# A change to a kernel

A Trainium2 kernel in Tile. Each change is traced through the code before it is run; then its result is given, and at the end why.

## The inputs

From the reference program:

~~~python
D_MODEL = 1024
BATCH = 1
SEQ = 512
DEPTH = 2
HEAD_DIM = 64
A_HEADS = 4
A_CONFIGS = ((128, 1), (512, 4), (2048, 16))
A_ROPE_DIMS = HEAD_DIM // 4
ROPE_THETA = 500000.0
B_Q_HEADS = 8
B_KV_HEADS = 2
B_AXIAL_THETA = 10000.0
C_HEADS = 4
C_ROWS_MAX = 8
C_COLS = 16
GRID_W = 64
Q_BLOCK = 128
D_FF = 4 * D_MODEL
A_WIDTH = A_HEADS * HEAD_DIM
B_Q_WIDTH = B_Q_HEADS * HEAD_DIM
B_KV_WIDTH = B_KV_HEADS * HEAD_DIM
C_WIDTH = C_HEADS * HEAD_DIM
N_BRANCHES = 3
QKV_COLS = 3 * A_WIDTH + B_Q_WIDTH + 2 * B_KV_WIDTH + 3 * C_WIDTH
IN_COLS = QKV_COLS + N_BRANCHES * D_MODEL
DEEPNORM_ALPHA = (2 * DEPTH) ** 0.25
DEEPNORM_BETA = (8 * DEPTH) ** -0.25
LN_EPS = 1e-5
RMS_EPS = 1e-6
NEG_INF = -1e30
kernel_name = "hybrid_dilated_axial_neighbourhood_encoder"
_drawn_inputs = setup_inputs
def setup_inputs(seed: int = 0) -> dict:
    key = jax.random.key(seed)
    ks = jax.random.split(key, 16)
    f32 = jnp.float32
    def normal(k, shape, scale):
        return jax.random.normal(k, shape, f32) * scale
    x = normal(ks[0], (BATCH, SEQ, D_MODEL), 1.0)
    w_in = normal(ks[1], (DEPTH, D_MODEL, IN_COLS), D_MODEL ** -0.5)
    b_gate = normal(ks[2], (DEPTH, N_BRANCHES * D_MODEL), 0.02)
    q_norm_b = 1.0 + normal(ks[3], (DEPTH, HEAD_DIM), 0.02)
    k_norm_b = 1.0 + normal(ks[4], (DEPTH, HEAD_DIM), 0.02)
    rpb_c = normal(ks[5], (DEPTH, C_HEADS, 2 * C_ROWS_MAX - 1, 2 * C_COLS - 1), 0.1)
    w_branch_a = normal(ks[6], (DEPTH, A_WIDTH, D_MODEL), A_WIDTH ** -0.5 * DEEPNORM_BETA)
    w_branch_b = normal(ks[7], (DEPTH, B_Q_WIDTH, D_MODEL), B_Q_WIDTH ** -0.5 * DEEPNORM_BETA)
    w_branch_c = normal(ks[8], (DEPTH, C_WIDTH, D_MODEL), C_WIDTH ** -0.5 * DEEPNORM_BETA)
    w_out = normal(ks[9], (DEPTH, D_MODEL, D_MODEL), D_MODEL ** -0.5 * DEEPNORM_BETA)
    ln1_g = 1.0 + normal(ks[10], (DEPTH, D_MODEL), 0.02)
    ln1_b = normal(ks[11], (DEPTH, D_MODEL), 0.02)
    w_up = normal(ks[12], (DEPTH, D_MODEL, D_FF), D_MODEL ** -0.5)
    w_down = normal(ks[13], (DEPTH, D_FF, D_MODEL), D_FF ** -0.5 * DEEPNORM_BETA)
    ln2_g = 1.0 + normal(ks[14], (DEPTH, D_MODEL), 0.02)
    ln2_b = normal(ks[15], (DEPTH, D_MODEL), 0.02)
    return {"x": x, "w_in": w_in, "b_gate": b_gate, "q_norm_b": q_norm_b,
            "k_norm_b": k_norm_b, "rpb_c": rpb_c, "w_branch_a": w_branch_a,
            "w_branch_b": w_branch_b, "w_branch_c": w_branch_c, "w_out": w_out,
            "ln1_g": ln1_g, "ln1_b": ln1_b, "w_up": w_up, "w_down": w_down,
            "ln2_g": ln2_g, "ln2_b": ln2_b}
def setup_inputs(seed=0):
    import zlib
    import numpy as np
    out = dict(_drawn_inputs(seed))
    spreads = {}
    factors = {'b_gate': 8.0, 'q_norm_b': 8.0, 'k_norm_b': 8.0, 'rpb_c': 8.0, 'w_branch_b': 2.82}
    for name, (base, spread) in spreads.items():
        noise = np.random.default_rng([zlib.crc32(name.encode()), seed]).standard_normal(out[name].shape)
        drawn = base * np.exp(spread * noise) if base else spread * noise
        out[name] = __import__('jax').numpy.asarray(drawn.astype(out[name].dtype))
    for name, factor in factors.items():
        out[name] = (out[name] * factor).astype(out[name].dtype)
    return out
~~~

## The kernel

This version passes the check below. Parts that the changes do not touch are left out, as marked.

~~~python
from collections import deque
from contextlib import ExitStack, nullcontext
import numpy as np
import concourse.bass as bass
import concourse.tile as tile
from concourse import mybir
from concourse._compat import with_exitstack
from concourse.masks import make_identity
F32 = mybir.dt.float32
F32R = mybir.dt.float32r
AF = mybir.ActivationFunctionType
ALU = mybir.AluOpType
AX = mybir.AxisListType
P = 128
L = 2
S = 512
D = 1024
FF = 4096
KB = D // P
TB = S // P
HD = 64
GRID_W = 64
ROWS = S // GRID_W
CC = 16
RAWS = 2
AHEAD = 4
FIRST = [1, 1, 0, 0, 0, 0]
SQ = 32
NEG = -1e30
ALPHA = (2 * L) ** 0.25
LN_EPS = 1e-5
RMS_EPS = 1e-6
SCALE = HD ** -0.5
A_CONFIGS = ((128, 1), (512, 4), (2048, 16))
C_KEYS = {0: (0, 2), 1: (0, 3), 2: (1, 4), 3: (2, 4)}
C_OFF = {0: 0, 1: 256, 2: 640, 3: 1024}
C_WID = 1280
LINE = 16
class Split:
    def __init__(self, hi, lo):
        self.hi, self.lo = hi, lo
    def __getitem__(self, i):
        return Split(self.hi[i], self.lo[i])
    def map(self, f):
        return Split(f(self.hi), f(self.lo))
class Work:
    def __init__(self):
        self.queue = deque()
        self.owed = 0.0
    def add(self, *generators):
        self.queue.extend(generators)
    def step(self):
        try:
            return next(self.queue[0])
        except StopIteration:
            self.queue.popleft()
            return 0
    def pump(self, cost):
        self.owed += cost
        while self.queue and self.owed > 0:
            c = self.step()
            if c is None:
                break
            self.owed -= c
        self.owed = min(self.owed, 0.0)
    def finish(self, generator):
        while generator in self.queue:
            if self.step() is None:
                raise RuntimeError("blocked")
    def flush(self):
        while self.queue:
            if self.step() is None:
                raise RuntimeError("blocked")
class Chores:
    def __init__(self):
        self.queue = []
        self.turn = 0
    def add(self, generator):
        self.queue.append([generator, 0])
    def step(self, waits):
        for c in self.queue:
            if waits and c[1] > self.turn:
                continue
            try:
                n = next(c[0])
            except StopIteration:
                self.queue.remove(c)
                return True
            if n is not None:
                c[1] = self.turn + n
                return True
        return False
    def pump(self):
        self.turn += 1
        self.step(True)
        if len(self.queue) > 2:
            self.step(True)
    def flush(self):
        while self.queue:
            if not self.step(False):
                raise RuntimeError("blocked")
@with_exitstack
def encoder(ctx: ExitStack, tc: tile.TileContext, x, x_t, w_qkv, w_c, w_gate, b_gate, qn, kn, rpb,
            w_ba, w_bb, w_bc, w_out, ln1_g, ln1_b, w_up, w_down, ln2_g, ln2_b,
            mask_a, rope_a, rope_b, out):
    nc = tc.nc
    const = ctx.enter_context(tc.tile_pool(name="const", bufs=1))
    wts = ctx.enter_context(tc.tile_pool(name="wts", bufs=1))
    glob = ctx.enter_context(tc.tile_pool(name="glob", bufs=1))
    dram = ctx.enter_context(tc.tile_pool(name="dram", bufs=1, space=bass.MemoryType.DRAM))
    edge = ctx.enter_context(tc.tile_pool(name="edge", bufs=1, side="right"))
    edge.tile([P, LINE // 2], F32, name="edge")
    psum = ctx.enter_context(tc.tile_pool(name="psum", bufs=1, space=bass.MemoryType.PSUM))
    GROUPS = {"pss": (0, 2), "psk": (2, 5), "psc": (2, 5), None: (5, 8)}
    turns = {}
    ordered = [False]
    def bank(name):
        group = GROUPS.get(name, GROUPS[None]) if ordered[0] else (0, 8)
        n = turns.get(group, 0)
        turns[group] = n + 1
        return psum.tile([P, 512], F32, tag=f"ps{group[0] + n % (group[1] - group[0])}", name=name)
    soon = []
    def later(f):
        if ordered[0]:
            soon.append(f)
        else:
            f()
    def catch_up():
        todo = soon[:]
        soon.clear()
        for f in todo:
            f()
    def f32(ap):
        return ap.bitcast(F32)
    ident = const.tile([P, P], F32, name="ident")
    make_identity(nc, ident)
    nhalf = const.tile([P, 16], F32, name="nhalf")
    nc.vector.memset(nhalf, -0.5)
    def mm3(ps, lhs, rhs, start, stop):
        nc.tensor.matmul(ps, lhs.hi, rhs.hi, start=start, stop=False)
        nc.tensor.matmul(ps, lhs.hi, rhs.lo, start=False, stop=False)
        nc.tensor.matmul(ps, lhs.lo, rhs.hi, start=False, stop=stop)
    extra = [None]
    def cuts(i):
        return [slice(0, 512), slice(512, 1024)] if i < 2 else [slice(None)]
    class Stream:
        def __init__(self):
            self.todo, self.issued, self.ready = deque(), deque(), deque()
            self.used = [0, 0]
            self.turn, self.burst = 0, 1
            self.lead = False
            self.split_count = self.issue_count = 0
        def plan(self, srcs, more=None):
            more = more or [0] * len(srcs)
            self.todo.extend(zip(srcs, more))
        def split(self):
            raw, more, _ = self.issued.popleft()
            pool = extra[0] if more else wts
            self.used[more] += 1
            hi = pool.tile([P, 1024], F32R, tag="whi", name="whi", bufs=AHEAD)
            lo = pool.tile([P, 1024], F32R, tag="wlo", name="wlo", bufs=AHEAD)
            for s in cuts(self.split_count):
                nc.scalar.activation(hi[:, s], raw[:, s], AF.Copy)
                nc.vector.tensor_tensor(lo[:, s], raw[:, s], f32(hi[:, s]), op=ALU.subtract)
            self.split_count += 1
            w = Split(hi, lo)
            w.more = more
            self.ready.append(w)
        def issue(self):
            while self.todo and len(self.issued) < RAWS:
                src, more = self.todo.popleft()
                raw = wts.tile([P, 1024], F32, tag="raw", name="raw", bufs=RAWS)
                for s in cuts(self.issue_count):
                    nc.sync.dma_start(raw[:, s], src[:, s])
                self.issue_count += 1
                self.issued.append((raw, more, self.turn))
        def advance(self):
            self.turn += 1
            n = self.burst
            if self.lead:
                self.issue()
            while n and self.issued and self.issued[0][2] < self.turn:
                more = self.issued[0][1]
                if self.used[more] == AHEAD:
                    break
                self.split()
                n -= 1
            if not self.lead:
                self.issue()
        def take(self, k):
            if not self.ready and soon:
                catch_up()
            if not self.ready:
                self.issue()
                self.split()
            w = self.ready.popleft()
            later(self.advance)
            v = w.map(lambda t: t.rearrange("p (k n) -> p k n", k=k))
            v.more = w.more
            return v
        def free(self, w):
            self.used[w.more] -= 1
    stream = Stream()
    def split_psum(dst, ps, scale=None):
        if scale is None:
            nc.scalar.activation(dst.hi, ps, AF.Copy)
            nc.vector.tensor_tensor(dst.lo, ps, f32(dst.hi), op=ALU.subtract)
        else:
            nc.scalar.activation(dst.hi, ps, AF.Copy, scale=scale)
            nc.vector.scalar_tensor_tensor(dst.lo, ps, scale, f32(dst.hi), op0=ALU.mult, op1=ALU.subtract)
    xT = Split(glob.tile([P, TB, KB, P], F32R, name="xTh"), glob.tile([P, TB, KB, P], F32R, name="xTl"))
    def transpose_in(tb, row):
        for g in range(2):
            ps = bank("pst")
            for j in range(4):
                k = 4 * g + j
                nc.tensor.transpose(ps[:, j * P:(j + 1) * P], row[:, k * P:(k + 1) * P], ident)
            split_psum(xT[:, tb, 4 * g:4 * g + 4], ps.rearrange("p (a b) -> p a b", a=4))
    def load_x(pool, src):
        xs = []
        for tb in range(TB):
            t = pool.tile([P, D], F32, tag=f"x{tb}", name="x")
            nc.sync.dma_start(t, src[tb * P:(tb + 1) * P, :])
            xs.append(t)
        return xs
    def add_stats(pool, z, ps, n, scale, st):
        s = slice(n * 512, (n + 1) * 512)
        nc.vector.scalar_tensor_tensor(z[:, s], z[:, s], scale, ps, op0=ALU.mult, op1=ALU.add)
        if st is not None:
            nc.vector.bn_stats(st[:, n], z[:, s])
    def layer_norm(pool, z, st, gb, after=None):
        mv = pool.tile([P, LINE], F32, tag="mv", name="mv", bufs=4)[:, :2]
        nc.vector.bn_aggr(mv, st.rearrange("p a b -> p (a b)"))
        ve = pool.tile([P, LINE], F32, tag="ve", name="ve", bufs=4)[:, :2]
# ... lines 235 to 241 left out
    def stats_tile(pool):
        return pool.tile([P, LINE], F32, tag="st", name="st", bufs=4)[:, :12].rearrange("p (a b) -> p a b", a=2)
    def load_gb(pool, g, b):
        t = pool.tile([P, 2, D], F32, tag="gb", name="gb", bufs=1)
        for i, v in enumerate((g, b)):
            nc.sync.dma_start(t[:, i], bass.AP(tensor=v.tensor, offset=v.offset, ap=[[0, P], [1, D]]))
        return t
    ropea = const.tile([P, 2, TB, 16], F32, name="ropea")
    ropeb = const.tile([P, 2, TB, HD], F32, name="ropeb")
    def by_columns(t):
        return t.rearrange("p (r q c) -> p q r c", r=ROWS, q=TB, c=CC)
    def blocks(t):
        return t.rearrange("p (q r c) -> p q r c", r=ROWS, q=TB, c=CC)
    def as_is(t):
        return t
    def attention(l, keep, qk, open_heads):
        work = Work()
        V, raws = {}, {}
        flags = set()
        chores = Chores()
        def value_tile():
            return pool.tile([P, TB, 2, 2 * HD], F32R, tag="v", name="v", bufs=3)
        def put_value(v, ps):
            split_psum(Split(v[..., :HD], v[..., HD:]), ps)
        def raw_tile(name, n):
            raws[name] = qk.tile([P, TB, n], F32, tag="rw", name="rw", bufs=1)
        def project(n, evac, cost, before=None, order=None):
            per = 1024 // n
            nw = KB // per
            w, ps = [], {}
            order = order or [(tb, i) for tb in range(TB) for i in range(nw)]
            for tb, i in order:
                if before:
                    before(tb, i)
                while len(w) <= i:
                    w.append(stream.take(per))
                if i == 0:
                    ps[tb] = bank("psq")[:, :n]
                for j in range(per):
                    k = i * per + j
                    mm3(ps[tb], xT[:, tb, k], w[i][:, j], k == 0, k == KB - 1)
                    yield cost
                if tb == TB - 1:
                    stream.free(w[i])
                if i == nw - 1:
                    later(lambda tb=tb: evac(tb, ps[tb]))
        def a_qk(tb, ps):
# ... lines 289 to 293 left out
            t1 = qk.tile([P, 8, 16], F32, tag="ra1", name="ra1", bufs=1)
            t2 = qk.tile([P, 8, 16], F32, tag="ra2", name="ra2", bufs=1)
# ... lines 296 to 300 left out
            nc.vector.tensor_tensor(t2[:, :, 8:16], v[:, :, 0:8], s1, op=ALU.mult)
            nc.vector.tensor_tensor(x1, t1, t2, op=ALU.add)
        def a_v(tb, ps):
            if tb == 0:
                V["a"] = [value_tile(), value_tile()]
            for i in range(2):
                put_value(V["a"][i][:, tb], ps[:, i * P:(i + 1) * P].rearrange("p (h d) -> p h d", d=HD))
        def b_kv(tb, ps):
            if tb == 0:
                assert "a1" in flags
                raw_tile("b", 640)
                V["b"] = value_tile()
            nc.scalar.activation(raws["b"][:, tb, 512:], ps[:, :P], AF.Copy)
            put_value(V["b"][:, tb], ps[:, P:].rearrange("p (h d) -> p h d", d=HD))
        def b_q(tb, ps):
            nc.scalar.activation(raws["b"][:, tb, :512], ps, AF.Copy)
            chores.add(norm_rotate(tb))
        rotated = [0]
        def norm_rotate(tb):
            while rotated[0] < tb:
                yield None
            raw = raws["b"][:, tb]
            r = raw.rearrange("p (h d) -> p h d", d=HD)
            sq = pool.tile([P, 10, HD], F32, tag="sq", name="sq", bufs=2)
            nc.scalar.activation(sq, r, AF.Square)
            cs = pool.tile([P, 2, 2, HD], F32, tag="cs", name="cs", bufs=1)
            nc.vector.tensor_tensor(cs, gqk, ropeb[:, :, tb][:, None].to_broadcast([P, 2, 2, HD]), op=ALU.mult)
            yield 1
            ss = pool.tile([P, 2, LINE], F32, tag="ss", name="ss", bufs=2)[:, :, :10]
            nc.vector.tensor_reduce(ss[:, 0], sq, axis=AX.X, op=ALU.add)
            nc.vector.tensor_scalar(ss[:, 0], ss[:, 0], 1.0 / HD, RMS_EPS, op0=ALU.mult, op1=ALU.add)
            nc.gpsimd.tensor_tensor(ss[:, 1], ss[:, 0], nhalf[:, :10], op=ALU.pow)
            yield 2
            nc.vector.tensor_tensor(r, r, ss[:, 1][:, :, None].to_broadcast([P, 10, HD]), op=ALU.mult)
            t2 = pool.tile([P, 10, HD], F32, tag="sq", name="t2", bufs=2)
            spans = ((0, 8), (8, 10))
            for i, (h0, h1) in enumerate(spans):
                r4, t4 = (t[:, h0:h1].rearrange("p h (a b d) -> p h a b d", a=2, b=2) for t in (r, t2))
                sin = cs[:, i, 1].rearrange("p (a b d) -> p a b d", a=2, b=2)
                for b in range(2):
                    nc.gpsimd.tensor_tensor(t4[:, :, :, b], r4[:, :, :, 1 - b],
                                            sin[:, None, :, b].to_broadcast([P, h1 - h0, 2, 16]), op=ALU.mult)
            yield 2
            for i, (h0, h1) in enumerate(spans):
                nc.vector.tensor_tensor(r[:, h0:h1], r[:, h0:h1],
                                        cs[:, i, 0][:, None, :].to_broadcast([P, h1 - h0, HD]), op=ALU.mult)
            nc.vector.tensor_tensor(r, r, t2, op=ALU.add)
            rotated[0] += 1
            if tb == TB - 1:
                flags.add("b")
        def wide(out, name):
            w = stream.take(KB)
            ps = bank(name)
            out.append(ps)
            for k in range(KB):
                mm3(ps, w[:, k], xT[:, :, k], k == 0, k == KB - 1)
                yield 1
            stream.free(w)
        c_rows = {}
        def c_project(m):
            got = []
            yield from wide(got, "psr")
            c_rows[m] = keep.tile([P, S], F32, tag="t", name="ct", bufs=2)
            later(lambda: nc.scalar.activation(blocks(c_rows[m]), by_columns(got[0]), AF.Copy))
        def c_values(m):
            while m == 0 and "a" not in flags or m == 1 and ("a", 1) not in oT:
                yield None
            V["c", m] = value_tile()
            ps = bank("psv")
            for tb in range(TB):
                nc.tensor.transpose(ps[:, tb * P:(tb + 1) * P], c_rows[m][:, tb * P:(tb + 1) * P], ident)
            later(lambda: put_value(V["c", m], ps.rearrange("p (t h d) -> p t h d", t=TB, d=HD)))
            yield 0.5
        pairs = {}
        def transposed(raw, col):
            ps = bank("psk")
            for tb in range(TB):
                nc.tensor.transpose(ps[:, tb * P:(tb + 1) * P], raw[:, tb, col:col + P], ident)
            return ps
        def head_k(ps, h, src=as_is, dst=as_is):
            k = Split(pool.tile([P, S], F32R, tag="kh", name="kh", bufs=3),
                      pool.tile([P, S], F32R, tag="kl", name="kl", bufs=3))
            own, other = (slice(i * HD, (i + 1) * HD) for i in (h, 1 - h))
            nc.scalar.activation(dst(k.hi[own]), src(ps[own]), AF.Copy)
            yield 1
            nc.vector.tensor_tensor(dst(k.lo[own]), src(ps[own]), dst(f32(k.hi[own])), op=ALU.subtract)
            yield 1
            for t in (k.hi, k.lo):
                nc.sync.dma_start(f32(t)[other], f32(t)[own])
            return k
        def head_q(ps, h, src=as_is, dst=as_is):
            q = pool.tile([P, S], F32R, tag="qs", name="qs", bufs=3)
            own, other = (slice(i * HD, (i + 1) * HD) for i in (h, 1 - h))
            nc.scalar.activation(dst(q[own]), src(ps[own]), AF.Copy, scale=SCALE)
            yield 1
            cut = [slice(None)] if src is as_is else [(slice(None), i) for i in range(TB)]
            for i in cut:
                nc.vector.scalar_tensor_tensor(dst(q[other])[i], src(ps[own])[i], SCALE, dst(f32(q[own]))[i],
                                               op0=ALU.mult, op1=ALU.subtract)
            return q
        def c_pair(m):
            got = []
            yield from wide(got, "psc")
            yield from wide(got, "psc")
            chores.add(prepare("c", m, *got, (by_columns, blocks)))
            yield 1
        def prepare(name, m, qt, kt, how=()):
            while name == "c" and ("ac", "ca")[m] not in flags:
                yield None
            ks, qs = [], []
            for i in range(2):
                if kt is not None:
                    ks.append((yield from head_k(kt, i, *how)))
                    yield 1
            for i in range(2):
                qs.append((yield from head_q(qt, i, *how)))
                yield 1
            if name == "b":
                if kt is not None:
                    pairs["kb"] = ks
                ks = [pairs["kb"][m // 2]] * 2
            pairs[name, m] = ks, qs
            yield 1
        def make_pair(name, m):
            kt = None
            if name == "a":
                qt, kt = transposed(raws["a"], m * P), transposed(raws["a"], 256 + m * P)
            else:
                if m == 0:
                    kt = transposed(raws["b"], 512)
                qt = transposed(raws["b"], m * P)
            flags.add(f"{name}{m}")
            return prepare(name, m, qt, kt)
        bias = {}
        def load_bias(h):
            bias[h] = pool.tile([P, C_WID], F32, tag="bias", name="bias", bufs=2)
            nc.sync.dma_start(bias[h], rpb[l, h])
        def keys_of(name, qb):
            return C_KEYS[qb] if name == "c" else (0, TB)
        class Block:
            def __init__(self, name, h, qb):
                self.at = name, h, qb
                self.keys = keys_of(name, qb)
                self.n = (self.keys[1] - self.keys[0]) * P
            def multiply(self):
                name, h, qb = self.at
                ks, qs = pairs[name, h // 2]
                q, k = qs[h % 2], ks[h % 2]
                at = slice(self.keys[0] * P, self.keys[1] * P)
                self.ps = bank("pss")[:, :self.n]
                nc.tensor.matmul(self.ps, q[:, qb * P:(qb + 1) * P], k.hi[:, at], start=True, stop=False)
                nc.tensor.matmul(self.ps, q[:, qb * P:(qb + 1) * P], k.lo[:, at], start=False, stop=True)
            def maximum(self):
                name, h, qb = self.at
                self.p = pool.tile([P, S], F32, tag="p", name="p", bufs=3)[:, :self.n]
                self.st = pool.tile([P, LINE], F32, tag="stat", name="stat", bufs=4)
                if name == "b":
                    nc.vector.tensor_reduce(self.st[:, 1:2], self.ps, axis=AX.X, op=ALU.max, negate=True)
                else:
                    add = (maska[:, (3 - qb) * P:(3 - qb) * P + S] if name == "a"
                           else bias[h][:, C_OFF[qb]:C_OFF[qb] + self.n])
                    nc.vector.tensor_tensor_reduce(self.p, self.ps, add, -1.0, 3e38, ALU.add, ALU.min, self.st[:, 1:2])
            def exponential(self):
                s, sign = (self.ps, 1.0) if self.at[0] == "b" else (self.p, -1.0)
                nc.scalar.activation(self.p, s, AF.Exp, bias=self.st[:, 1:2], scale=sign, accum_out=self.st[:, 2:3])
            def normalize(self):
                nc.vector.reciprocal(self.st[:, 3:4], self.st[:, 2:3])
                nc.gpsimd.tensor_scalar(self.p, self.p, self.st[:, 3:4], 1.0, op0=ALU.mult, op1=ALU.mult)
        squares, parts = {}, {}
        def turn(name, h, qb, p):
            if qb == 0:
                n = len(squares)
                sq = pool.tile([P, 4, TB, TB, SQ], F32, tag=f"tx{n % 3}", name="tx", bufs=1)
# ... lines 474 to 482 left out
        def gather(name, h, ms, queues=(nc.sync,)):
            n, sq = squares[name, h]
            if ms[0] == 0:
                lo = pool.tile([P, 4, TB, P], F32R, tag=f"ptl{n % 2}", name="ptl", bufs=1)
                parts[name, h] = Split(None, lo)
            lo = parts[name, h].lo
            for m in ms:
                i, j = m % 4, m // 4
                queues[m % len(queues)].dma_start(f32(lo)[j * SQ:(j + 1) * SQ, i],
                                                  sq[i * SQ:(i + 1) * SQ, j].rearrange("a k q b -> a k (q b)"))
        def chosen(t, q0, q1):
            return t.rearrange("p i (q b) -> p i q b", q=TB)[:, :, q0:q1]
        def settle(name, h, kbs, engines=(nc.gpsimd, nc.gpsimd)):
            pt = parts[name, h]
            if pt.hi is None:
                pt.hi = pool.tile([P, 4, TB, P], F32R, tag=f"tx{squares[name, h][0] % 3}", name="pth", bufs=1)
            for kb in kbs:
                q = keys_of(name, kb)
                hi, lo = chosen(pt.hi[:, :, kb], *q), chosen(pt.lo[:, :, kb], *q)
                nc.scalar.activation(hi, f32(lo), AF.Copy)
                engines[kb % 2].tensor_tensor(lo, f32(lo), f32(hi), op=ALU.subtract)
        oT = {}
        def values(name, h):
            v = {"a": lambda: V["a"][h // 2][:, :, h % 2], "b": lambda: V["b"][:, :, h // 4],
                 "c": lambda: V["c", h // 2][:, :, h % 2]}[name]()
            pt = parts.pop((name, h))
            po = bank("pso")
            order = (1, 2, 0, 3) if name == "c" else range(TB)
            for i, kb in enumerate(order):
                q0, q1 = keys_of(name, kb)
                to = chosen(po.rearrange("p (i r) -> p i r", i=4), q0, q1)
                for n, part in enumerate((pt.hi, pt.lo)):
                    nc.tensor.matmul(to, v[:, kb], chosen(part[:, :, kb], q0, q1), start=(i, n) == (0, 0),
                                     stop=(i, n) == (TB - 1, 1), skip_group_check=True)
            chores.add(evict(name, h, po))
        def evict(name, h, po):
            yield 1
            half = (h % 2) * HD
            if half == 0:
                oT["part"] = pool.tile([P, S], F32, tag="of", name="of", bufs=1)
            of = oT["part"]
            dst, a, b = of[half:half + HD], po[:HD], po[HD:]
            if name == "c":
                to = dst.rearrange("p (i r q c) -> p i r q c", i=4, r=2, q=TB)
                cut = [(lambda t, r=r: t.rearrange("p (i q r c) -> p i r q c", i=4, q=TB, r=2)[:, :, r], to[:, :, r])
                       for r in range(2)]
            else:
                cut = [(lambda t: t.rearrange("p (i q b) -> p i q b", i=4, q=TB), dst.rearrange("p (q i b) -> p i q b", q=TB, i=4))]
            for f, to in cut:
                nc.scalar.activation(to, f(a), AF.Copy)
            yield 1
            for f, to in cut:
                nc.vector.tensor_tensor(to, to, f(b), op=ALU.add)
            if half:
                yield 1
                m = h // 2
                slot = {"a": (0, 1), "c": (2, 3), "b": (4, 0, 1, 2)}[name][m]
                o = Split(keep.tile([P, S], F32R, tag=f"oh{slot}", name="oh", bufs=1),
                          keep.tile([P, S], F32R, tag=f"ol{slot}", name="ol", bufs=1))
                nc.scalar.activation(o.hi, of, AF.Copy)
                yield 1
                nc.vector.tensor_tensor(o.lo, of, f32(o.hi), op=ALU.subtract)
                oT[name, m] = o
        merged = [None] * KB
        def gate(br, m, out):
            got = []
            yield from wide(got, "psg")
            j = br * KB + m
            later(lambda: nc.scalar.activation(out, got[0], AF.Tanh, bias=hb[:, j:j + 1], scale=0.5))
        def gates_a(ms):
            for m in ms:
                merged[m] = keep.tile([P, S], F32, tag=f"mg{m}", name="mg", bufs=1)
                yield from gate(0, m, merged[m])
        wbr = {}
        def branch(name, m, t):
            nk = 4 if name == "b" else 2
            per = 8 // nk
            if m % per == 0:
                wbr[name] = stream.take(8)
            w = wbr[name]
            ps = bank("psb")
            for k in range(nk):
                mm3(ps, w[:, (m % per) * nk + k], oT[name, k], k == 0, k == nk - 1)
                yield 1
            if m % per == per - 1:
                stream.free(w)
            later(lambda: close_branch(name, m, t, ps))
        def close_branch(name, m, t, ps):
            nc.vector.scalar_tensor_tensor(t, t, 1.0, ps, op0=ALU.add, op1=ALU.mult)
            if name != "a":
                nc.gpsimd.tensor_tensor(merged[m], merged[m], t, op=ALU.add)
        def branch_a():
            while ("a", 1) not in oT:
                yield None
            for m in range(KB):
                yield from branch("a", m, merged[m])
        def half_gate(name, m):
            t = keep.tile([P, S], F32, tag="t", name="t", bufs=2)
            yield from gate({"b": 1, "c": 2}[name], m, t)
            return t
        def gated(name, m, t=None):
            if t is None:
                t = yield from half_gate(name, m)
            yield from branch(name, m, t)
        def branch_c():
            ts = []
            for m in range(KB + 1):
                if m < KB:
                    ts.append((yield from half_gate("c", m)))
                if m:
                    while ("c", 1) not in oT:
                        yield None
                    yield from gated("c", m - 1, ts[m - 1])
        g = lambda br, ms: [w_gate[l, br * KB + m] for m in ms]
        stream.plan(g(0, (0, 1)) + [w_qkv[l, i] for i in (10, 11)])
        stream.plan([w_c[l, i] for i in (0, 2, 4, 1, 3)])
        stream.plan([w_qkv[l, i] for i in (6, 7, 8, 9)] + [w_c[l, 5]])
        stream.plan(g(0, range(2, 8)) + [w_ba[l, 0], w_ba[l, 1]])
        for m in range(KB):
            stream.plan(g(2, [m]) + ([w_bc[l, m // 4]] if m in (1, 5) else []))
        cp = [c_pair(0), c_pair(1)]
        bq = project(512, b_q, 1)
        def before(tb, i):
            if l == 0:
                if i == 0 and tb < 2:
                    late.popleft()()
                if (tb, i) in ((0, 3), (1, 3)):
                    late.popleft()()
            elif i == 0 and tb in (1, 2):
                late.popleft()()
        order = None
        if l == 0:
            order = [(tb, i) for i in range(4) for tb in range(2)] + [(tb, i) for tb in (2, 3) for i in range(4)]
        work.add(project(512, a_qk, 1, before, order))
        with tc.manual_schedule() if l == 0 else nullcontext():
            work.flush()
        pool = open_heads()
        hb = keep.tile([P, 4 * KB], F32, tag="hb", name="hb")[:, :3 * KB]
        nc.sync.dma_start(hb, b_gate[l])
        nc.vector.tensor_scalar(hb, hb, 0.5, None, op0=ALU.mult)
        gqk = pool.tile([P, 2, 2, HD], F32, tag="gqk", name="gqk", bufs=1)
        for i, w in enumerate((qn, kn)):
            nc.sync.dma_start(gqk[:, i], bass.AP(tensor=w.tensor, offset=w[l].offset, ap=[[0, P], [HD, 2], [1, HD]]))
        if l == 0:
            nc.sync.dma_start(ropeb, rope_b)
        maska = pool.tile([P, 3 * P + S], F32, tag="bias", name="maska", bufs=2)
        nc.sync.dma_start(maska, mask_a)
        work.add(project(256, a_v, 0.5))
        work.pump(4)
        chores.add(make_pair("a", 0))
        while chores.queue:
            chores.pump()
            work.pump(2)
        work.flush()
        load_bias(0)
        work.add(gates_a((0, 1)), project(256, b_kv, 0.5), cp[0], c_project(0), cp[1], c_values(0), bq,
                 c_project(1), gates_a((2,)), c_values(1), gates_a(range(3, 8)), branch_a(), branch_c())
        slots = [(name, h, qb) for name, n in (("a", 4), ("c", 4), ("b", 8)) for h in range(n) for qb in range(TB)]
        rate = {"a": 2.2, "c": 2.5, "b": 1.75}
        def need(key):
            if key[:2] == ("c", 0) or key[:2] == ("c", 2):
                work.finish(cp[key[1] // 2])
            if key == ("b", 0):
                work.finish(bq)
            if key[1] % 2 == 0 and (key[0], key[1] // 2) not in pairs:
                if key == ("b", 0) and "b0" not in flags:
                    chores.flush()
                    chores.add(make_pair("b", 0))
                chores.flush()
        todo = [Block(*x) for x in slots]
        def score(i):
            if i < len(slots):
                if slots[i][2] == 0:
                    need(slots[i][:2])
                todo[i].multiply()
                if slots[i][2] == TB - 1:
                    flags.add(slots[i][0] + "abcdefgh"[slots[i][1]])
        def soften(i):
            if i < len(slots):
                todo[i].maximum()
                todo[i].exponential()
        def head_of(i):
            return slots[i][:2]
        stream.lead = True
        with tc.manual_schedule():
            ordered[0] = True
            for i in range(2):
                score(i)
                soften(i)
            todo[0].normalize()
            for i, (name, h, qb) in enumerate(slots):
                if i + 1 < len(slots):
                    todo[i + 1].normalize()
                score(i + 2)
                turn(name, h, qb, todo[i].p)
                if i >= 2 * TB and qb < 3:
                    settle(*head_of(i - 2 * TB), ((0, 1), (2,), (3,))[qb])
                catch_up()
                soften(i + 2)
                chores.pump()
                work.pump(rate[name])
                catch_up()
                if i >= TB:
                    gather(*head_of(i - TB), range(4 * qb, 4 * qb + 4))
                if i >= 2 * TB and qb == 3:
                    values(*head_of(i - 2 * TB))
                    if head_of(i - 2 * TB) == ("a", 1):
                        flags.add("a")
                if name == "a" and h == 1 and qb == 0:
                    chores.add(make_pair("a", 1))
                if qb == 2 and (name, h) in (("a", 3), ("c", 0), ("c", 1)):
                    load_bias(1 if name == "a" else h + 2)
                if "b" in flags and "cc" in flags and "b0" not in flags:
                    chores.add(make_pair("b", 0))
                if name == "b" and h % 2 == 1 and h < 7 and qb == 0:
                    chores.add(make_pair("b", h // 2 + 1))
                chores.pump()
                work.pump(rate[name])
            gather(*head_of(-1), range(16), (nc.sync, nc.scalar))
            settle(*head_of(-1 - TB), range(TB))
            while work.queue:
                work.pump(1)
                catch_up()
                chores.pump()
            ordered[0] = False
        stream.plan(g(1, (0, 1)) + [w_bb[l, 0]])
        stream.plan([a for m in range(2, KB) for a in g(1, [m]) + ([w_bb[l, m // 2]] if m % 2 else [])])
        def drain(gen):
            for n in range(1000):
                try:
                    next(gen)
                except StopIteration as e:
                    return e.value
                if n % 3 == 2:
                    catch_up()
                    chores.pump()
        def tail():
            ordered[0] = True
            a, b = slots[-1 - TB][:2], slots[-1][:2]
            ts = []
            with tc.manual_schedule():
                values(*a)
                ts.append(drain(half_gate("b", 0)))
                settle(*b, range(TB), (nc.vector, nc.gpsimd))
                ts.append(drain(half_gate("b", 1)))
                values(*b)
                chores.flush()
            for m in range(KB):
                with tc.manual_schedule():
                    drain(gated("b", m, ts[m]))
                    if m + 2 < KB:
                        ts.append(drain(half_gate("b", m + 2)))
                    catch_up()
                if m == KB - 1:
                    ordered[0] = stream.lead = False
                yield merged[m]
        return tail
    def token_major(lhs, n_k, half_done, done, between=None):
        ps = [[bank("psd") for _ in range(2)] for _ in range(TB)]
        held = []
        def step(k, w, tb, n):
            mm3(ps[tb][n], lhs[k][:, tb * P:(tb + 1) * P], w[:, n], k == 0, k == n_k - 1)
        for k in range(n_k):
            w = stream.take(2)
            if k < n_k - 4:
                for tb in range(TB):
                    for n in range(2):
                        step(k, w, tb, n)
                stream.free(w)
            else:
                held.append((k, w))
        for tb in range(TB):
# ... lines 755 to 766 left out
    xp = right.enter_context(tc.tile_pool(name="x", bufs=1, side="right", reuse_waits="tile"))
    extra[0] = right.enter_context(tc.tile_pool(name="early", bufs=1, side="right", reuse_waits="tile"))
    stream.plan([w_qkv[0, i] for i in range(6)], FIRST)
    def split_x(tb, t, cut):
        for s in cut:
            nc.scalar.activation(xT.hi[:, tb, s], t[:, s], AF.Copy)
            nc.vector.tensor_tensor(xT.lo[:, tb, s], t[:, s], f32(xT.hi[:, tb, s]), op=ALU.subtract)
    for tb in range(TB):
        t = xp.tile([P, KB, P], F32, tag=f"x{tb}", name="xt")
# ... lines 776 to 778 left out
        late.append(lambda tb=tb, t=t, cut=cut: split_x(tb, t, cut))
# ... lines 780 to 782 left out
    for l in range(L):
        with ExitStack() as left:
            def pool(stack, name, side="left"):
                return stack.enter_context(tc.tile_pool(name=f"{name}{l}", bufs=1, side=side, reuse_waits="tile"))
            keep = pool(left, "keep")
            with ExitStack() as inner:
                def open_heads():
                    right.close()
                    return pool(inner, "heads")
# ... lines 792 to 801 left out
            with ExitStack() as inner:
# ... lines 803 to 806 left out
                for m in range(KB):
                    if m:
                        sums.append(next(tail))
                    t = Split(mix.tile([P, S], F32R, tag=f"mh{m}", name="mh"),
                              mix.tile([P, S], F32R, tag=f"ml{m}", name="ml"))
# ... lines 812 to 815 left out
                def half_done(tb, n, ps):
                    add_stats(mix, xs[tb], ps, n, ALPHA, st[tb])
                def done(tb):
                    layer_norm(mix, xs[tb], st[tb], gb)
                    late.append(lambda: transpose_in(tb, xs[tb]))
                def between(tb):
                    if tb > 1:
                        late.popleft()()
# ... lines 824 to 828 left out
            if l < L - 1:
                x_dram = dram.tile([S, D], F32, name="x_dram")
            for half in range(2):
                hid = []
                def hidden(m, ps):
                    r = mlp.tile([P, S], F32, tag="r", name="r", bufs=2)
                    nc.scalar.activation(r, ps, AF.Relu)
                    nc.vector.tensor_tensor(r, r, r, op=ALU.mult)
                    t = Split(mlp.tile([P, S], F32R, tag=f"hh{m}", name="hh"),
                              mlp.tile([P, S], F32R, tag=f"hl{m}", name="hl"))
                    split_psum(t, r)
                    hid.append(t)
# ... lines 841 to 856 left out
                def half_done(tb, n, ps):
                    add_stats(mlp, xs[tb], ps, n, 1.0 if half else ALPHA, st[tb] if half else None)
# ... lines 859 to 866 left out
                def between(tb):
                    if half and l < L - 1 and tb > 1:
                        late.popleft()()
# ... lines 870 to 881 left out
    def angles(p, half, theta):
        inv = np.float32(theta) ** (-np.arange(half, dtype=np.float32) / np.float32(half))
        return (p.astype(np.float32)[:, None] * inv.astype(np.float32)[None, :]).astype(np.float32)
    def table(*angs):
        cos = np.concatenate([np.concatenate([np.cos(a)] * 2, -1) for a in angs], -1)
        sin = np.concatenate([np.concatenate([-np.sin(a), np.sin(a)], -1) for a in angs], -1)
        t = np.stack([cos, sin]).astype(np.float32)
        return np.ascontiguousarray(t.reshape(2, TB, P, -1).transpose(2, 0, 1, 3))
# ... lines 890 to 898 left out
    for qb in range(TB):
# ... lines 900 to 902 left out
        at = (rk[None] - rq[qb][:, None] + 7) * 31 + np.clip(ck[None] - cq[qb][:, None] + 15, 0, 30)
        idx.append(np.where(ok, at, 15 * 31))
    return mask_a, rope_a, rope_b, np.concatenate(idx, -1)
def _by_features(w, n):
    k, m = w.shape
    return w.reshape(k // P, P, m // n, n).transpose(2, 1, 0, 3).reshape(m // n, P, -1)
def _by_rows(w, n):
    k = w.shape[0]
    per = 1024 // n
    return w.reshape(k // P // per, per, P, n).transpose(0, 2, 1, 3).reshape(-1, P, 1024)
def _swap(g):
    return np.stack([g, g.reshape(-1, 2, 2, 16)[:, :, ::-1].reshape(g.shape)], 1)
def kernel(x, w_in, b_gate, q_norm_b, k_norm_b, rpb_c, w_branch_a, w_branch_b, w_branch_c, w_out,
# ... lines 916 to 924 left out
    def branch(w):
        k = w.shape[0]
        m = 8 // (k // P)
        return w.reshape(k // P, P, 8 // m, m, P).transpose(2, 1, 3, 0, 4).reshape(-1, P, 1024)
# ... lines 929 to 950 left out
    args = [nc.dram_tensor(k, v.shape, mybir.dt.from_np(v.dtype), kind="ExternalInput").ap() for k, v in arrays.items()]
    args.append(nc.dram_tensor("out", (S, D), F32, kind="ExternalOutput").ap())
# ... lines 953 to 957 left out
~~~

## The check

Each version is built for the chip and then run in the instruction-level simulator with its race detector on. The run must end, and the outputs must be finite and agree with the reference within bounds. A version can fail by a data race, a semaphore race, a deadlock, NaN or inf, wrong values, a read of memory that it has not written, or a refusal by the build. The simulator fills memory that was never written with NaN and refuses most reads of bytes that still belong to an earlier tile. Tile gives a tile its slot at its first write; tiles of one tag take their slots in the order in which the code first writes them, while other ready work may be reordered; a deadlock over slots is found when the kernel is built. The race detector takes semaphore waits and drains, with what follows from them, as order. Queue order serves between TensorE's matmuls and transposes, except in the row-tile case below; on another engine it does not order a compute instruction's write after an earlier compute instruction's read, whatever the distance. It also counts as data races, when nothing orders them, two engines on one PSUM bank and 32-partition quadrant, reads included; two matmuls from different row tiles of one tiling mode into one bank and quadrant; and two Pool instructions in which different Q7 cores both read or both write the same 16 partitions, the cores being counted from each operand's start partition. A wait on an engine's compute instruction covers its earlier compute instructions. Most reads of SBUF or PSUM bytes last written under another tensor's name are refused, padding included.

## Change 1, to the kernel above

~~~diff
--- before.py
+++ after.py
@@ -93,7 +93,7 @@
     def pump(self):
         self.turn += 1
         self.step(True)
-        if len(self.queue) > 2:
+        if len(self.queue) > 1:
             self.step(True)
     def flush(self):
         while self.queue:
@@ -125,11 +125,16 @@
             soon.append(f)
         else:
             f()
+    chain = []
     def catch_up():
         todo = soon[:]
         soon.clear()
         for f in todo:
             f()
+        for c in chain[:]:
+            if next(c, None) is None:
+                chain.remove(c)
+        stream.advance()
     def f32(ap):
         return ap.bitcast(F32)
     ident = const.tile([P, P], F32, name="ident")
@@ -179,7 +184,7 @@
             n = self.burst
             if self.lead:
                 self.issue()
-            while n and self.issued and self.issued[0][2] < self.turn:
+            while n and self.issued and self.issued[0][2] + (2 if self.lead else 0) < self.turn:
                 more = self.issued[0][1]
                 if self.used[more] == AHEAD:
                     break
@@ -188,13 +193,12 @@
             if not self.lead:
                 self.issue()
         def take(self, k):
-            if not self.ready and soon:
-                catch_up()
             if not self.ready:
                 self.issue()
                 self.split()
             w = self.ready.popleft()
-            later(self.advance)
+            if not ordered[0]:
+                self.advance()
             v = w.map(lambda t: t.rearrange("p (k n) -> p k n", k=k))
             v.more = w.more
             return v
@@ -317,13 +321,13 @@
             chores.add(norm_rotate(tb))
         rotated = [0]
         def norm_rotate(tb):
-            while rotated[0] < tb:
+            while rotated[0] < tb - 1:
                 yield None
             raw = raws["b"][:, tb]
             r = raw.rearrange("p (h d) -> p h d", d=HD)
             sq = pool.tile([P, 10, HD], F32, tag="sq", name="sq", bufs=2)
             nc.scalar.activation(sq, r, AF.Square)
-            cs = pool.tile([P, 2, 2, HD], F32, tag="cs", name="cs", bufs=1)
+            cs = pool.tile([P, 2, 2, HD], F32, tag="cs", name="cs", bufs=2)
             nc.vector.tensor_tensor(cs, gqk, ropeb[:, :, tb][:, None].to_broadcast([P, 2, 2, HD]), op=ALU.mult)
             yield 1
             ss = pool.tile([P, 2, LINE], F32, tag="ss", name="ss", bufs=2)[:, :, :10]
@@ -371,7 +375,9 @@
                 nc.tensor.transpose(ps[:, tb * P:(tb + 1) * P], c_rows[m][:, tb * P:(tb + 1) * P], ident)
             later(lambda: put_value(V["c", m], ps.rearrange("p (t h d) -> p t h d", t=TB, d=HD)))
             yield 0.5
-        pairs = {}
+        pairs = {"kb": []}
+        heads = [(name, h) for name, n in (("a", 4), ("c", 4), ("b", 8)) for h in range(n)]
+        scored = set()
         def transposed(raw, col):
             ps = bank("psk")
             for tb in range(TB):
@@ -405,22 +411,21 @@
             chores.add(prepare("c", m, *got, (by_columns, blocks)))
             yield 1
         def prepare(name, m, qt, kt, how=()):
-            while name == "c" and ("ac", "ca")[m] not in flags:
-                yield None
-            ks, qs = [], []
+            ks, qs = pairs.setdefault((name, m), ([], []))
             for i in range(2):
-                if kt is not None:
+                before = heads.index((name, 2 * m + i)) - 3
+                while before >= 0 and heads[before] not in scored:
+                    yield None
+                if name != "b":
                     ks.append((yield from head_k(kt, i, *how)))
                     yield 1
-            for i in range(2):
+                else:
+                    if m == 0:
+                        pairs["kb"].append((yield from head_k(kt, i)))
+                        yield 1
+                    ks.append(pairs["kb"][m // 2])
                 qs.append((yield from head_q(qt, i, *how)))
                 yield 1
-            if name == "b":
-                if kt is not None:
-                    pairs["kb"] = ks
-                ks = [pairs["kb"][m // 2]] * 2
-            pairs[name, m] = ks, qs
-            yield 1
         def make_pair(name, m):
             kt = None
             if name == "a":
@@ -514,7 +519,7 @@
                 for n, part in enumerate((pt.hi, pt.lo)):
                     nc.tensor.matmul(to, v[:, kb], chosen(part[:, :, kb], q0, q1), start=(i, n) == (0, 0),
                                      stop=(i, n) == (TB - 1, 1), skip_group_check=True)
-            chores.add(evict(name, h, po))
+            chain.append(evict(name, h, po))
         def evict(name, h, po):
             yield 1
             half = (h % 2) * HD
@@ -542,6 +547,7 @@
                 nc.scalar.activation(o.hi, of, AF.Copy)
                 yield 1
                 nc.vector.tensor_tensor(o.lo, of, f32(o.hi), op=ALU.subtract)
+                yield 1
                 oT[name, m] = o
         merged = [None] * KB
         def gate(br, m, out):
@@ -576,8 +582,9 @@
                 yield None
             for m in range(KB):
                 yield from branch("a", m, merged[m])
-        def half_gate(name, m):
-            t = keep.tile([P, S], F32, tag="t", name="t", bufs=2)
+        def half_gate(name, m, t=None):
+            if t is None:
+                t = keep.tile([P, S], F32, tag="t", name="t", bufs=2)
             yield from gate({"b": 1, "c": 2}[name], m, t)
             return t
         def gated(name, m, t=None):
@@ -594,8 +601,8 @@
                         yield None
                     yield from gated("c", m - 1, ts[m - 1])
         g = lambda br, ms: [w_gate[l, br * KB + m] for m in ms]
-        stream.plan(g(0, (0, 1)) + [w_qkv[l, i] for i in (10, 11)])
-        stream.plan([w_c[l, i] for i in (0, 2, 4, 1, 3)])
+        stream.plan(g(0, (0, 1)) + [w_c[l, i] for i in (0, 2)] + [w_qkv[l, i] for i in (10, 11)])
+        stream.plan([w_c[l, i] for i in (4, 1, 3)])
         stream.plan([w_qkv[l, i] for i in (6, 7, 8, 9)] + [w_c[l, 5]])
         stream.plan(g(0, range(2, 8)) + [w_ba[l, 0], w_ba[l, 1]])
         for m in range(KB):
@@ -635,20 +642,22 @@
             work.pump(2)
         work.flush()
         load_bias(0)
-        work.add(gates_a((0, 1)), project(256, b_kv, 0.5), cp[0], c_project(0), cp[1], c_values(0), bq,
+        work.add(gates_a((0, 1)), cp[0], project(256, b_kv, 0.5), c_project(0), cp[1], c_values(0), bq,
                  c_project(1), gates_a((2,)), c_values(1), gates_a(range(3, 8)), branch_a(), branch_c())
-        slots = [(name, h, qb) for name, n in (("a", 4), ("c", 4), ("b", 8)) for h in range(n) for qb in range(TB)]
+        slots = [(name, h, qb) for name, h in heads for qb in range(TB)]
         rate = {"a": 2.2, "c": 2.5, "b": 1.75}
         def need(key):
             if key[:2] == ("c", 0) or key[:2] == ("c", 2):
                 work.finish(cp[key[1] // 2])
             if key == ("b", 0):
                 work.finish(bq)
-            if key[1] % 2 == 0 and (key[0], key[1] // 2) not in pairs:
-                if key == ("b", 0) and "b0" not in flags:
-                    chores.flush()
-                    chores.add(make_pair("b", 0))
-                chores.flush()
+            while key == ("b", 0) and "b" not in flags:
+                chores.step(False)
+            if key == ("b", 0) and "b0" not in flags:
+                chores.add(make_pair("b", 0))
+            while len(pairs.get((key[0], key[1] // 2), ((), ()))[1]) <= key[1] % 2:
+                if not chores.step(False):
+                    raise RuntimeError("blocked")
         todo = [Block(*x) for x in slots]
         def score(i):
             if i < len(slots):
@@ -656,7 +665,7 @@
                     need(slots[i][:2])
                 todo[i].multiply()
                 if slots[i][2] == TB - 1:
-                    flags.add(slots[i][0] + "abcdefgh"[slots[i][1]])
+                    scored.add(slots[i][:2])
         def soften(i):
             if i < len(slots):
                 todo[i].maximum()
@@ -682,52 +691,58 @@
                 chores.pump()
                 work.pump(rate[name])
                 catch_up()
-                if i >= TB:
-                    gather(*head_of(i - TB), range(4 * qb, 4 * qb + 4))
                 if i >= 2 * TB and qb == 3:
                     values(*head_of(i - 2 * TB))
                     if head_of(i - 2 * TB) == ("a", 1):
                         flags.add("a")
-                if name == "a" and h == 1 and qb == 0:
+                if i >= TB - 1:
+                    at = (i + 1) % TB
+                    gather(*head_of(i - at), range(4 * at, 4 * at + 4))
+                if (name, h, qb) == ("a", 0, 2):
                     chores.add(make_pair("a", 1))
                 if qb == 2 and (name, h) in (("a", 3), ("c", 0), ("c", 1)):
                     load_bias(1 if name == "a" else h + 2)
-                if "b" in flags and "cc" in flags and "b0" not in flags:
+                if "b" in flags and ("c", 1) in scored and "b0" not in flags:
                     chores.add(make_pair("b", 0))
-                if name == "b" and h % 2 == 1 and h < 7 and qb == 0:
+                if name == "b" and h % 2 == 0 and h < 6 and qb == 2:
                     chores.add(make_pair("b", h // 2 + 1))
                 chores.pump()
                 work.pump(rate[name])
-            gather(*head_of(-1), range(16), (nc.sync, nc.scalar))
+            gather(*head_of(-1), range(4, 16), (nc.sync, nc.scalar))
             settle(*head_of(-1 - TB), range(TB))
             while work.queue:
                 work.pump(1)
                 catch_up()
                 chores.pump()
             ordered[0] = False
-        stream.plan(g(1, (0, 1)) + [w_bb[l, 0]])
-        stream.plan([a for m in range(2, KB) for a in g(1, [m]) + ([w_bb[l, m // 2]] if m % 2 else [])])
+        for m in range(KB):
+            stream.plan(g(1, [m]) + [w_bb[l, i] for i, at in enumerate((2, 3, 5, 7)) if at == m])
         def drain(gen):
             for n in range(1000):
                 try:
                     next(gen)
                 except StopIteration as e:
                     return e.value
-                if n % 3 == 2:
+                if n % 2:
                     catch_up()
-                    chores.pump()
         def tail():
             ordered[0] = True
             a, b = slots[-1 - TB][:2], slots[-1][:2]
             ts = []
             with tc.manual_schedule():
+                ts.append(drain(half_gate("b", 0, pool.tile([P, S], F32, tag="p", name="t0", bufs=3))))
                 values(*a)
-                ts.append(drain(half_gate("b", 0)))
+                catch_up()
                 settle(*b, range(TB), (nc.vector, nc.gpsimd))
                 ts.append(drain(half_gate("b", 1)))
                 values(*b)
-                chores.flush()
-            for m in range(KB):
+                ts.append(drain(half_gate("b", 2)))
+                while chain:
+                    catch_up()
+                drain(gated("b", 0, ts[0]))
+                catch_up()
+            yield merged[0]
+            for m in range(1, KB):
                 with tc.manual_schedule():
                     drain(gated("b", m, ts[m]))
                     if m + 2 < KB:
~~~

### Trace

1. The diff, hunk by hunk.
 - `Chores.pump`: second step when more than one chore is queued (was two).
 - `catch_up`: also steps every generator in a new `chain` and calls `stream.advance()`.
 - `Stream.advance`: with `lead`, a raw tile is split two turns later. `take` loses its `catch_up`, and advances itself only while `ordered[0]` is false.
 - `norm_rotate`: may start one token block earlier; tag `cs` has 2 slots.
 - `prepare`: goes head by head (k, q, k, q), gated by `scored`, and publishes its lists at once.
 - `values`: `evict` goes to `chain`. `evict` yields before setting `oT`.
 - `half_gate` accepts a tile. `stream.plan` and `work.add` move `cp[0]` ahead of `b_kv`.
 - `need` steps chores until its head exists.
 - Main loop: gathers run one slot earlier, `make_pair("a", 1)` moves from i=4 to i=2, and the b pairs come earlier.
 - Tail: `t0` on tag `p`, one more half gate up front, and the plan is reordered.

2. Weight order. Takes now run gates 0 and 1, `cp[0]` (two), `b_kv` (256 columns, nw=2), `c_project(0)`, `cp[1]`, `bq` (four), `c_project(1)`. The plan gives g0, g1, w_c 0, 2, w_qkv 10, 11, w_c 4, 1, 3, w_qkv 6..9, w_c 5. They match. In the tail, half gates 0, 1, 2 are taken, then w_bb 0 (placed after gate 2); gated 1 needs no new weight; then gate 3, w_bb 1 (after gate 3) for m=2, gate 4, gate 5 after m=3, w_bb 2 for m=4. The plan puts w_bb 2 after gate 5. They match again.

3. Gathers. At i=3, at=0 gives head a0 pieces 0..3, after `turn(a,0,3)`. At i=4..6, at=1..3 gives pieces 4..15 of a0. At the last i=63, at=0 gives pieces 0..3 of the last head, and the closing call takes 4..15. All 16 are covered once. The body of `turn` is partly left out; the squares exist once all four blocks are turned.

4. `t0`. Tag `p`, [128,512] F32, equals the other tiles of that tag. Its writer is the Tanh, deferred by `later`; `close_branch` for m=0 is emitted by the `catch_up()` before `yield merged[0]`. So its last access precedes the point where the heads pool could close. ts[1] and ts[2] fill the two slots of tag `t`; ts[3] is written after `close_branch(1)` in the `soon` order.

5. PSUM banks of group (2,5), which `psk` and `psc` share with one turn counter. Does moving both `make_pair("a", 1)` and `cp[0]` keep each bank's readers ahead of its next writer? In layer 0 nothing in this group was taken before `ordered[0] = True`: pair a0 used group (0,8). At i=2, `transposed(raws["a"], m * P)` takes ps2 for qt, and the second call takes ps3 for kt. `cp[0]` then takes ps4 for its first `wide` and, with n=3, ps2 for its second.

6. When is the last read of qt in ps2 emitted? `prepare` for a1 advances one step per `chores.pump`, since each yield sets `c[1] = turn + 1`. With one chore in the queue, the pump's second step is not made, and it would find that chore waiting anyway. Head 2: k.hi, k.lo, DMA with append, q on ACT, q on DVE: steps 1 to 5. Head 3: steps 6 to 10. The gate for head 3 asks for index 3-3=0, a0, scored at score(3) in i=1, so it does not delay. Step 1 is the second pump of i=2. Steps 2, 3 fall in i=3; 4, 5 in i=4; 6, 7 in i=5; 8, 9 in i=6; step 10 is the first pump of i=7. So ps2 is read by ScalarE late in i=6 and by VectorE in i=7.

7. When does `cp[0]` first write its second bank? `owed` is at most 0 when the loop begins and essentially 0: the pre-loop pumps exceed a_v's total cost of 16, and the last is clamped by `min(self.owed, 0.0)`. Gates 0 and 1 cost 16, the first `wide` 8, so the first matmul of the second `wide` is unit 25. Each pump adds 2.2: ten pumps give 22, eleven give 24.2, and the loop runs until owed is not above 0, which reaches unit 25. Pumps 11 and 12 belong to i=5. So the matmul into the new ps2 tile is written at i=5, before steps 8 to 10 have been emitted; its q reads for both heads include head 3's, at i=6 and i=7.

8. Check of this count against the old text. There the pair was made at i=4 and the order was k, k, q, q, also ten steps, but the old `need` called `chores.flush()` at score(8) in i=6, so the last read, step 10, was written there. The second `wide` was unit 16+16+8+1=41; 18 pumps gave 39.6 (40 units), and pump 19, the first of i=9, gave 41.8. So the read came ahead. This order agrees with a version that ran. The move took 16 units (about 3.6 iterations) off the writer, while the last read went from i=6 to i=7.

9. Does a late reader do more than delay? A tile's slot is released only after all of its accessors, and the new tile of tag ps2 gets the slot at its first write. So the i=5 matmul waits for head 3's q on ScalarE (i=6) and VectorE (i=7). This region is under `tc.manual_schedule()`, where the written order appears to hold per engine. On TensorE, score(8) of i=6 stands behind the blocked matmul. `todo[8].maximum()` on VectorE reads its `pss` bank and stands ahead of step 10 on VectorE; `exponential` of block 8 stands ahead of step 9 on ScalarE. Hence: matmul waits for q, q is behind softmax of block 8, and that waits for score 8 behind the matmul. That is a cycle. No `need` call breaks it: score(8) needs only head 2, whose q was appended in step 5 at i=4.

10. Remaining places. Group None (three banks) sees at most about one new bank between catch_ups, and each evacuation is emitted at the next `catch_up`, so the removed `catch_up` in `take` does no harm there. `c_values(0)` reads `c_rows[0]` after all of `cp[1]`, 17 units later, so the deferred copy is already emitted. `norm_rotate` overlapping two blocks has two slots each of `cs` and `ss`; `sq` with `t2` is tighter, but it comes after i=5.

11. Weighing. The earliest fault is the reuse of ps2 at i=5 in layer 0, fixed by counting and independent of timing. The slot wait closes a cycle through TensorE, VectorE and ScalarE that the build should report as a deadlock. The one uncertainty is how strictly `manual_schedule` keeps the written order. The forecast is a deadlock.

Verdict before the run: it deadlocks (chance of passing: 10 in 100).

### Result

The version deadlocked.

~~~text
DeadlockException: Deadlock detected!
Tile psc_682 (needed by I-683, InstMatmult from kernel.py::145) is waiting for a slot of tag 'ps2' of pool 'psum' (bufs=1); all of that tag's slots are held by psk_568.
If the tiles on a line above must be live at the same time, raise bufs= for their tag or give some of them another tag.
  line 968, in kernel: with tile.TileContext(nc) as tc:
~~~

## Trying a fix

Step 9 found this cycle: `psc_682`, written by matmul I-683, needs the `ps2` slot held by `psk_568`, the first transpose of `make_pair("a", 1)`. The repair holds each second `wide` in `c_pair` until the preceding pair's second q read is emitted.

~~~diff
--- before.py
+++ after.py
@@ -408,4 +408,7 @@
             got = []
             yield from wide(got, "psc")
+            last = ("c", 0) if m else ("a", 1)
+            while len(pairs.get(last, ((), ()))[1]) < 2:
+                yield None
             yield from wide(got, "psc")
             chores.add(prepare("c", m, *got, (by_columns, blocks)))
~~~

Pair a1 finishes in the first chores pump of i=7, so the held matmul then follows all reads of `ps2`. The pause discards about 8.8 units. Pair c0 should finish at i=13, before `cp[1]` reaches `ps4` at i=16, and c0's first head exists before `need` at i=14. Restoring the old work order instead would put that `ps4` write at i=14, before its last read. The remaining risk is a hidden fault in the left-out parts or the other moved work. Chance of passing: 77 in 100.

The patched version passed the check.

The run confirms that holding the second `wide` until pair a1's last q read removes the deadlock; it was a check in the simulator, not on a chip. The patch cures the fault for the check. It puts off some projection work: by the count, the first work pump of i=5 reaches the gate after unit 24 with 0.2 left, and the next three pumps, the last of i=5 and both of i=6, stop there at once. The pause therefore discards 6.8 units, not the about 8.8 given before the run. The same gate covers `cp[1]`, where by the count it never waits, so no run tested that half. `make_pair` takes `psk` banks from the same group without such a gate and still rests on counts.

## Why change 1 failed

The rule that decides the case is about slots: a tag's slot passes on only after its holder's last access. Under `tc.manual_schedule()` that access must not be written behind work that has to wait for the writer, be it for its data or behind it in an engine's queue. Before the change the last read of the old ps2 tile was written ahead of the next writer: the old `need` called `chores.flush()` at score(8) in i=6, and the writer came in i=9.

On a chip. The build stops while the instructions are being ordered, so no program exists and nothing reaches a chip.

On a chip. The build stops while the instructions are being ordered, so no program exists and nothing reaches a chip.

The trace in hindsight. Steps 5 to 7 and 9 decided it, and they hold: bank rotation, the reader's last step, the writer's unit and the cycle over three engines recount as written. Step 8's count of the old kernel's writer holds too.

Step 10 has one false clause: not each evacuation of group None is emitted at the next `catch_up`. `values` appends `evict` to `chain`, and `evict` reads its `pso` bank only at the second (ScalarE) and third (VectorE) `catch_up` after that. This was not what failed. Its "at most about one new bank between catch_ups" was an estimate, not a count; the patched version keeps those lines and passed.

Step 9's "appears to hold per engine" was a guess that the deadlock bears out, against the doubt that step 11 kept. No second fault showed.

To carry over. When work is moved under `tc.manual_schedule()`, find for each shared tag where the next writer of a slot and the old tile's last access are written, down to the order of the calls within one iteration. A writer that is written first deadlocks where that last access then stands behind work that has to wait for the writer.
